# A change to a kernel

A Trainium2 kernel in Tile. Each change is traced through the code before it is run; then its result is given, and at the end why.

## The inputs

From the reference program:

~~~python
D_MODEL = 1024
BATCH = 1
SEQ = 512
DEPTH = 2
CTX_LEN = 256
GRID_W = 64
N_MIXERS = 4
MLP_HIDDEN = 4 * D_MODEL
N_MOD = 6
NORM_EPS = 1e-6
NEG_INF = -1e30
ATTN_HEADS = 16
ATTN_KV_HEADS = 4
ATTN_GROUP = ATTN_HEADS // ATTN_KV_HEADS
HEAD_DIM = D_MODEL // ATTN_HEADS
WINDOW = 128
ATTN_BLOCK = 128
ROPE_BASE = 10000.0
ROPE_AXIS_DIM = HEAD_DIM // 2
ROPE_FREQS = ROPE_AXIS_DIM // 2
GLA_HEADS = 4
GLA_KEY_DIM = D_MODEL // 2
GLA_VAL_DIM = D_MODEL
GLA_DK = GLA_KEY_DIM // GLA_HEADS
GLA_DV = GLA_VAL_DIM // GLA_HEADS
GLA_GATE_RANK = 16
GLA_TAU = 16.0
SCAN_CHUNK = 64
RWKV_HEAD_SIZE = 64
RWKV_HEADS = D_MODEL // RWKV_HEAD_SIZE
RWKV_DECAY_RANK = 64
RWKV_AAA_RANK = 64
RWKV_GATE_RANK = 128
RWKV_LN_EPS = 64e-5
L2_EPS = 1e-12
HGRN_EXPAND = 128
HGRN_HEADS = D_MODEL // HGRN_EXPAND
HGRN_FORGET_DIM = HGRN_HEADS * HGRN_EXPAND
HGRN_IN_DIM = D_MODEL // HGRN_HEADS
N_ATTN_LAYERS = (DEPTH + 3) // N_MIXERS
N_GLA_LAYERS = (DEPTH + 2) // N_MIXERS
DEPTH_2 = 1
CHUNK = 64
def setup_inputs(seed=0):
    out = dict(first_inputs(seed))
    for name, value in second_inputs(seed + 1).items():
        if name != "x":
            out[name + "_2"] = value
    return out
def setup_inputs(seed=0):
    import zlib
    import numpy as np
    out = dict(_drawn_inputs(seed))
    spreads = {}
    factors = {'g_post_mix': 3.098,
     'g_pre_mlp': 3.933,
     'g_post_mlp': 3.417,
     'attn_sink': 8.0,
     'gla_g_norm': 5.267,
     'mix_norm_gain_2': 5.508,
     'b_gate_2': 8.0,
     'q_gain_2': 8.0,
     'k_gain_2': 8.0,
     'rel_bias_2': 7.785,
     'ssm_lambda_re_2': 188.592,
     'ssm_lambda_im_2': 10.226,
     'ssm_log_step_2': 3.302,
     'ssm_b_re_2': 23.326,
     'ssm_b_im_2': 21.641,
     'ssm_c_re_2': 23.464,
     'ssm_c_im_2': 23.508,
     'b_glu_2': 36.629,
     'group_bias_2': 64.0,
     'expert_bias_2': 64.0,
     'ffn_norm_gain_2': 8.0}
    for name, (base, spread) in spreads.items():
        noise = np.random.default_rng([zlib.crc32(name.encode()), seed]).standard_normal(out[name].shape)
        drawn = base * np.exp(spread * noise) if base else spread * noise
        out[name] = jnp.asarray(drawn.astype(out[name].dtype))
    for name, factor in factors.items():
        out[name] = (out[name] * factor).astype(out[name].dtype)
    return out
~~~

## The kernel

This version passes the check below. Parts that the changes do not touch are left out, as marked.

~~~python
import math
from contextlib import ExitStack
import numpy as np
import concourse.bass as bass
import concourse.tile as tile
from concourse import mybir
from concourse.masks import make_identity
F32 = mybir.dt.float32
F32R = mybir.dt.float32r
BF = mybir.dt.bfloat16
I32 = mybir.dt.int32
U32 = mybir.dt.uint32
# ... lines 13 to 16 left out
P = 128
D = 1024
KC = 8
# ... lines 20 to 23 left out
def _unit_in(w, c=256):
    k, n = w.shape
    return np.ascontiguousarray(
        w.reshape(k // P, P, n // c, c).transpose(2, 1, 0, 3).reshape(n // c, P, -1))
def _unit_out(w):
    k, n = w.shape
    return np.ascontiguousarray(
        w.reshape(k // 256, 2, P, n).transpose(0, 2, 1, 3).reshape(k // 256, P, -1))
def _cols(v):
    return np.ascontiguousarray(v.reshape(-1, P).T)
def _rope_tables():
    inv = (10000.0 ** (-np.arange(16, dtype=np.float32) * 2.0 / 32)).astype(np.float32)
    pos = np.arange(L)
    ang = np.stack([(pos // 64).astype(np.float32)[:, None] * inv,
                    (pos % 64).astype(np.float32)[:, None] * inv], axis=1)
    cos, sin = np.cos(ang).astype(np.float32), np.sin(ang).astype(np.float32)
    t = np.zeros((2, P, L), np.float32)
# ... lines 41 to 46 left out
class Small:
    def __init__(self):
        self.parts, self.at, self.n = [], {}, 0
    def add(self, name, a):
        a = np.ascontiguousarray(a, np.float32).reshape(P, -1)
# ... lines 52 to 54 left out
    def array(self):
        return np.concatenate(self.parts, axis=1)
def prep(i):
    o = {}
    g = lambda n: np.asarray(i[n], np.float32)
    s = Small()
    o["x"] = g("x")[0].reshape(4, P, D)
    o["ctx"] = g("ctx")[0].reshape(2, P, D)
    cc = np.zeros((P, KC, 2), np.float32)
    cc[:, :, 0] = g("c")[0].reshape(KC, P).T
# ... lines 65 to 76 stand in the diff
        for half in range(2):
            h = (2 * (t // 4) + half) * 4 + t % 4
            perm += list(range(h * 64, h * 64 + 64))
    o["w_o0"] = _unit_out(g("attn_w_o")[0][perm])
    o["w_in2"] = _unit_in(g("w_in_2")[0])
    o["w_glu"] = _unit_in(g("w_glu_2")[0], 512)
    wb = g("w_branch_2")[0]
    o["w_br"] = np.concatenate([_unit_in(wb[:512], 512), _unit_in(wb[512:], 512)])
    o["w_out2"] = _unit_out(g("w_out_2")[0])
    rows = np.arange(P)[:, None] - (np.arange(512)[None, :] - 384)
    o["rel"] = np.ascontiguousarray(g("rel_bias_2")[0][:, np.clip(rows, -63, 256) + 63])
    gp = lambda a: np.ascontiguousarray(
        a.reshape((16, 2, 64) + a.shape[2:]).transpose((1, 2, 0) + tuple(range(3, a.ndim + 1))).reshape((P, 16) + a.shape[2:]))
    o["ssm_b"] = np.stack([gp(g("ssm_b_re_2")[0]), gp(g("ssm_b_im_2")[0])], axis=1)
    o["ssm_c"] = np.stack([gp(g("ssm_c_re_2")[0].transpose(0, 2, 1)), gp(g("ssm_c_im_2")[0].transpose(0, 2, 1))], axis=1)
    s.add("ssm_lre", gp(g("ssm_lambda_re_2")[0]))
    s.add("ssm_lim", gp(g("ssm_lambda_im_2")[0]))
    s.add("ssm_ls", gp(np.broadcast_to(g("ssm_log_step_2")[0][:, None], (32, 64))))
# ... lines 95 to 98 left out
    s.add("q_gain", np.broadcast_to(g("q_gain_2")[0], (P, 64)))
    s.add("k_gain", np.broadcast_to(g("k_gain_2")[0], (P, 64)))
    wgu = np.concatenate([g("w_e_gate_2")[0], g("w_e_up_2")[0]], axis=2)
    wgu = wgu.reshape(16, 2, 4, P, 512).transpose(0, 1, 3, 2, 4).reshape(16, 2, P, 2048)
    wd = g("w_e_down_2")[0].reshape(16, 1, 2, P, D).transpose(0, 1, 3, 2, 4).reshape(16, 1, P, 2048)
    o["w_e"] = np.concatenate([wgu, wd], axis=1)
    wr = np.concatenate([g("w_group_router_2")[0], g("w_expert_router_2")[0]], axis=1)
    o["w_router"] = np.ascontiguousarray(wr.reshape(KC, P, 20).transpose(1, 0, 2))
    s.add("r_bias", np.broadcast_to(np.concatenate([g("group_bias_2")[0], g("expert_bias_2")[0]]), (P, 20)))
    o["ffn_gain"] = g("ffn_norm_gain_2")[0]
    s.add("ffn_gain", _cols(g("ffn_norm_gain_2")[0]))
    o["gla_in"] = _unit_in(g("gla_w_in")[0])
    o["w_o1"] = _unit_out(g("gla_w_o")[0])
    o["gla_down"] = np.ascontiguousarray(
        g("gla_w_gate_down")[0].reshape(2, KC, P, 16).transpose(2, 1, 0, 3)).reshape(P, KC, 32)
    o["gla_down"] = np.ascontiguousarray(np.concatenate([o["gla_down"]] * 3, axis=2))
    up = np.zeros((P, 2, 512), np.float32)
# ... lines 116 to 121 left out
    s.add("sink", np.broadcast_to(g("attn_sink")[0], (P, 16)))
# ... lines 123 to 125 left out
class Kern:
    def __init__(self, tc, A, at):
        self.tc, self.nc, self.A, self.at = tc, tc.nc, A, at
        self.stack = ExitStack()
        e = self.stack.enter_context
# ... lines 131 to 142 left out
        self.identb = self.c.tile([P, P], BF, name="identb")
# ... lines 144 to 146 left out
        self.sides = {"left": "left", "right": "right"}
        self.mhalf = self.c.tile([P, 4], F32, name="mhalf")
        nc.vector.memset(self.mhalf, -0.5)
    def right(self, name, bufs=1):
        return self.tc.tile_pool(name=name, bufs=bufs, side=self.sides["right"])
    def left(self, name, bufs=1):
        return self.tc.tile_pool(name=name, bufs=bufs, side=self.sides["left"])
    def opened(self, pool):
        st = ExitStack()
        return st.enter_context(pool), st
    def scratch(self, side="right"):
        st = ExitStack()
        self.s = st.enter_context(self.tc.tile_pool(name="scratch", bufs=1, side=side))
        return st
    def residual(self, ctx):
        lat = self.stack.enter_context(self.left("xl"))
        return [(lat if i < 4 else ctx).tile([P, D], F32, name=self.nm("x")) for i in range(6)]
    def sm(self, name):
        a, n = self.at[name]
        return self.small[:, a:a + n]
    def nm(self, s):
        self.n += 1
        return f"{s}_{self.n}"
    def raw(self, ap, tag="raw"):
        r = self.w.tile([P, 2048], F32, tag=tag, name=self.nm("raw"))
        self.loaded = self.nc.sync.dma_start(r, ap).ins
        return r
    def unit(self, ap, r=None, to=None, after=None, pool=False):
        r = self.raw(ap) if r is None else r
        hi, lo = to or (self.w.tile([P, 2048], F32R, tag="w" + x, name=self.nm("w" + x)) for x in ("hi", "lo"))
# ... lines 177 to 201 left out
    def rsqrt(self, ss, n, dim):
# ... lines 203 to 210 left out
        for _ in range(3):
# ... lines 212 to 215 left out
    def sumsq(self, x, n=D):
        ss = self.tiny(1)
        junk = self.s.tile([P, D], BF, tag="junk", name=self.nm("junk"))
        self.nc.scalar.activation(junk[:, :n], x, AF.Square, accum_out=ss)
        return ss
    def prenorm(self, x, scale, shift, h, col, wide=True, dv=0, pool=False):
        nc = self.nc
        hi, lo = h
        r = self.rsqrt(self.sumsq(x), 1, D)
        xn = self.s.tile([P, D], F32, tag="xn", name=self.nm("xn"))
        scaled = nc.vector.tensor_scalar(xn, x, r, None, op0=ALU.mult).ins
        f = self.s.tile([P, KC, P], F32, tag="h", name=self.nm("h"))
        if wide:
            b = self.bank2().rearrange("p (k t) -> p k t", k=KC)
            bs = [b[:, k, :] for k in range(KC)]
        else:
            bs = [b[:, k * P:k * P + P] for b in (self.bank(), self.bank()) for k in range(4)]
        for k, b in enumerate(bs):
            nc.tensor.transpose(b, xn[:, k * P:(k + 1) * P], self.ident)
        for k, b in enumerate(bs):
            if k < dv:
# ... lines 237 to 248 left out
    def postnorm(self, x, y, gate, pool=True):
        nc = self.nc
        ss2 = self.tiny(2)
        w = D // len(y)
        for n, b in enumerate(y):
            junk = self.s.tile([P, D], BF, tag="junk", name=self.nm("junk"))
            nc.scalar.activation(junk[:, :w], b, AF.Square, accum_out=ss2[:, n:n + 1])
# ... lines 256 to 259 left out
        r = self.rsqrt(ss, 1, D)
        if len(y) == 1:
            if not pool:
                nc.vector.scalar_tensor_tensor(y[0], y[0], r, gate, op0=ALU.mult, op1=ALU.mult)
                nc.vector.tensor_add(x, x, y[0])
                return
            nc.gpsimd.tensor_mul(y[0], y[0], gate)
            nc.vector.scalar_tensor_tensor(x, y[0], r, x, op0=ALU.mult, op1=ALU.add)
            return
        for n, b in enumerate(y):
            d = slice(n * w, n * w + w)
            t = self.s.tile([P, D], F32, tag="pn", name=self.nm("pn"))[:, d]
            nc.vector.scalar_tensor_tensor(t, b, r, gate[:, d], op0=ALU.mult, op1=ALU.mult)
            nc.vector.tensor_add(x[:, d], x[:, d], t)
    def mod_init(self):
        nc = self.nc
        self.csil = self.c.tile([P, KC, 32], F32, name="csil")
        nc.vector.memset(self.csil, 0.0)
        nc.scalar.activation(self.csil[:, :, 0:2], self.sm("c").rearrange("p (k b) -> p k b", b=2), AF.Silu)
        self.modT = [self.c.tile([P, 48, 2], F32, name=f"modT{l}") for l in range(2)]
        self.aff = {}
    def mod_half(self, pool, l, m, half, tag="rows", raws=("raw", "raw"), own=None):
        nc = self.nc
        b = self.bank()
        for u in range(2):
            w = self.A[f"w_mod{l}"][4 * m + 2 * half + u]
            if own:
                r = own.tile([P, 2048], F32, tag="mraw", name=self.nm("raw"), bufs=4)
                nc.sync.dma_start(r, w)
            else:
                r = self.raw(w, raws[u])
            for kk in range(2):
                for st in range(4):
                    kc = 4 * kk + st
                    nc.tensor.matmul(b[32 * st:32 * st + 32, u * 256:u * 256 + 256], self.csil[:, kc, :],
                                     r[:, kc * 256:kc * 256 + 256], start=kk == 0, stop=kk == 1,
                                     skip_group_check=True)
        rows = pool.tile([P, 4, P], F32, tag=tag, name=self.nm("rows"), bufs=1)
        nc.scalar.copy(rows, b.rearrange("p (k t) -> p k t", k=4))
        b = self.bank()
        for k in range(4):
            nc.tensor.transpose(b[:, k * P:k * P + P], rows[:, k], self.ident)
        c0 = 8 * m + 4 * half
        v = b.rearrange("p (k s r) -> p k r s", k=4, s=4)[:, :, 0:2, :]
        nc.vector.tensor_reduce(self.modT[l][:, c0:c0 + 4, :], v, axis=AX.X, op=ALU.add)
# ... lines 305 to 310 stand in the diff
        if (l, which) not in self.aff:
            self.aff[l, which] = [self.c.tile([P, 2, KC], F32, name=self.nm("aff")) for _ in range(2)]
        sc, sh = self.aff[l, which]
        gp = self.sm(f"g_pre_{which}{l}")
        at = lambda m: slice(8 * m + ks.start, 8 * m + ks.stop)
        for b in range(2):
            nc.vector.scalar_tensor_tensor(sc[:, b, ks], self.modT[l][:, at(m0 + 1), b], 1.0, gp[:, ks],
                                           op0=ALU.add, op1=ALU.mult)
            nc.vector.tensor_copy(sh[:, b, ks], self.modT[l][:, at(m0), b])
        return sc, sh
    def mod_gate(self, l, which, b, pool):
        nc = self.nc
        m = 2 if which == "mix" else 5
        v = self.tiny(KC)
        nc.vector.tensor_mul(v, self.modT[l][:, 8 * m:8 * m + 8, b], self.sm(f"g_post_{which}{l}"))
        out = pool.tile([P, D], F32, tag=f"gate{b}", name=self.nm("gate"))
        ps = self.bank2()
        for k in range(KC):
            nc.tensor.matmul(ps[:, k * P:k * P + P], v[:, k:k + 1].to_broadcast([P, P]), self.ident,
# ... lines 330 to 332 left out
    def inproj(self, hs, unit, m, outs, kcs=KC):
        wh, wl = unit
        n = wh.shape[1] // kcs
        for kc in range(kcs):
            c = slice(kc * n + m * P, kc * n + m * P + P)
            self.mm3s(outs, wh[:, c], wl[:, c], [h[0][:, kc, :] for h in hs], [h[1][:, kc, :] for h in hs],
# ... lines 339 to 359 left out
def first_norm(K, h):
    nc, A = K.nc, K.A
    hi, lo = h
    K.mod_init()
    with K.left("start") as sp, K.scratch():
        xT = sp.tile([P, KC, NCTX + L], F32, name="xT")
        xs = []
        for i in range(6):
            xs.append(sp.tile([P, D], F32, tag="xi", name=K.nm("x"), bufs=6))
            nc.sync.dma_start(xs[i], A["ctx"][i] if i < 2 else A["x"][i - 2])
        def turned(i, x):
            r = K.rsqrt(K.sumsq(x), 1, D)
            nc.vector.tensor_scalar(x, x, r, None, op0=ALU.mult)
            b = K.bank2().rearrange("p (k t) -> p k t", k=KC)
            for kc in range(KC):
                nc.tensor.transpose(b[:, kc, :], x[:, kc * P:(kc + 1) * P], K.ident)
            nc.scalar.copy(xT[:, :, i * P:i * P + P], b)
# ... lines 377 to 385 left out
        for half in range(2):
            for m in (1, 0):
                K.mod_half(sp, 0, m, half, own=sp)
            raw = K.raw(A["w_qkv"][4 + half])
            sc, sh = K.mod_affine(0, "mix", slice(4 * half, 4 * half + 4))
            for i in range(0 if half else 6):
                turned(i, xs[i])
            for kc in range(4 * half, 4 * half + 4):
                affine(kc)
                if kc % 4 == 0:
                    units.append(K.unit(None, raw))
    return units
def layer0_attn(K):
    tc, nc, A = K.tc, K.nc, K.A
    st = ExitStack()
    rp = st.enter_context(K.right("rope"))
    rope = rp.tile([P, 2, L], F32, name="rope")
    hp = st.enter_context(K.right("h0"))
    h0 = K.pair(hp, "h0", [P, KC, NCTX + L])
# ... lines 405 to 408 left out
    with ExitStack() as left:
        qp = left.enter_context(tc.tile_pool(name="qkv", bufs=1))
        Q = [qp.tile([P, NCTX + L], F32R, name=K.nm("Q")) for _ in range(16)]
        KH = [qp.tile([P, NCTX + L], F32R, name=K.nm("KH")) for _ in range(4)]
        KL = [qp.tile([P, NCTX + L], F32R, name=K.nm("KL")) for _ in range(4)]
        V = qp.tile([P, 6, 256], F32, name="v")
        mask = qp.tile([P, 2, P], BF, name="mask")
# ... lines 416 to 420 left out
        sk = qp.tile([P, 3, 16], BF, name="sk")
        sr = qp.tile([P, 16], F32, name="sr")
        sink3 = qp.tile([3, 16], BF, name="sink3")
        one3 = qp.tile([3, P], BF, name="one3")
        nc.vector.memset(one3, 1.0)
        nc.vector.tensor_copy(sk[:, 0], K.sm("sink"))
        nc.vector.tensor_sub(sr, K.sm("sink"), sk[:, 0])
# ... lines 428 to 432 left out
        with st:
            swap = [(i + 16) % 32 for i in range(32)]
            def qk_chunk(u, m, isq):
# ... lines 436 to 441 left out
                nc.vector.stream_shuffle(t, b[:, 512:], swap)
# ... lines 443 to 464 left out
                    for a, s, o in ((0, lo_, hi_), (1, hi_, lo_)):
                        q = Q[4 * c + 2 * m + a]
                        nc.scalar.copy(q[s], r[s])
                        nc.vector.tensor_sub(q[o], r[s], q[s].bitcast(F32))
        K.ctx_pool, K.ctx_close = K.opened(K.right("xc"))
        K.opool = ExitStack()
# ... lines 471 to 478 stand in the diff
                bl = qb - 2
                w0, w1 = (max(bl - 1, 0), min(bl + 1, 3)) if lat else (0, -1)
                nl = (w1 - w0 + 1) * P
                a0 = 512 - nl
                n = nl + NCTX + 1
                qs = slice(qb * P, qb * P + P)
                nmx, den = K.tiny(4), K.tiny(4)
                pr = []
                if lat and j % 2 == 0:
                    three = K.w.tile([P, 2048], F32, tag="wlo", name=K.nm("p3"))[:, :1926]
                    three = three.rearrange("p (g n) -> p g n", g=3)
                for g in range(4):
# ... lines 491 to 514 left out
                    nc.gpsimd.tensor_mul(p[:, :n - 1], p[:, :n - 1], den[:, g:g + 1].to_broadcast([P, n - 1]))
                    pr.append(p)
                    yield
                done.append((qb, j, pr, den, [2 + w for w in range(w0, w1 + 1)] + [0, 1]))
            def values(*two):
                qb, j, _, _, tiles = two[0]
                nt = len(tiles)
                O = K.bank()
                for c, kt in enumerate(tiles):
                    if c % 2 == 0:
                        n_t[0] += n_t[0] > 0
                        if n_t[0] % 3:
                            w = K.w.tile([P, 2048], F32, tag="whi", name=K.nm("pt"))
# ... lines 528 to 530 left out
                    for i, (_, _, pr, _, _) in enumerate(two):
                        T = K.bank()
                        for g in range(4):
                            nc.tensor.transpose(T[:, g * P:g * P + P], pr[g][:, c * P:c * P + P], K.ident)
                        x = (c % 2 * 2 + i) * 512
                        ts.append(w[:, x:x + 512])
                        if i:
                            nc.vector.tensor_copy(ts[i], T)
                        else:
                            nc.scalar.copy(ts[i], T)
# ... lines 541 to 544 left out
                    if c < nt - 1:
                        yield
# ... lines 547 to 554 left out
            for x in range(12):
                qb, jj = ctx.pop(0) if x % 3 == 2 else lat.pop(0)
                for i in range(2):
                    for n, _ in enumerate(scores(qb, 2 * jj + i)):
                        if n != 1:
                            next(last, None)
                        if n == 1 and (x > 8 or i == 0) and mods:
                            K.mod_half(ap, *mods.pop(0))
                for _ in last:
                    pass
                last = values(*done[-2:])
            n_t[0] = 0
            for _ in last:
# ... lines 568 to 574 stand in the diff
    with K.tc.tile_pool(name="wres", bufs=1, side=K.sides[side]) as wp:
        def split(i, o, t):
            oh = wp.tile([P, KC, P], F32R, tag="oh", name=K.nm("oh"), bufs=2)
            ol = wp.tile([P, KC, P], F32R, tag="ol", name=K.nm("ol"), bufs=2)
            for kcs, x in o if isinstance(o, list) else [(slice(0, KC), o)]:
                nc.scalar.copy(oh[:, kcs], x[:, :, t * P:t * P + P])
                nc.vector.tensor_sub(ol[:, kcs], x[:, :, t * P:t * P + P], oh[:, kcs].bitcast(F32))
            return oh, ol
        us = [pre[u] if pre else K.unit(w_units[u]) for u in range(2)]
        now = split(*tiles[0])
        for u in range(2, 4):
            r = K.raw(w_units[u])
            hi, lo = (wp.tile([P, 2048], F32R, name=K.nm("wr")) for _ in range(2))
# ... lines 588 to 594 left out
        for x, (i, _, _) in enumerate(tiles):
            oh, ol = now
            bs = [K.bank(), K.bank()]
            if halves and x == len(tiles) - 1:
                for n, b in enumerate(bs):
# ... lines 600 to 602 left out
                finish(*last)
                last = i, bs
                break
            for kc in range(KC):
                wh, wl = us[kc // 2]
                n = [slice(0, 512), slice(512, 1024)]
                K.mm3s(bs, oh[:, kc, :], ol[:, kc, :], [wh[:, kc % 2, x] for x in n],
                       [wl[:, kc % 2, x] for x in n], kc == 0, kc == KC - 1)
                if kc == 0 and x + 1 < len(tiles):
                    now = split(*tiles[x + 1])
                if last and kc == cut:
# ... lines 614 to 620 stand in the diff
    where = [(g, t) for g, n in enumerate(nts) for t in range(n)]
    with tc.tile_pool(name="mlp", bufs=1, side=side) as mp, tc.tile_pool(name="mlph", bufs=4, side=side) as hp:
        acc = [mp.tile([P, D], F32, name=K.nm("acc")) for _ in range(ntile)]
        hid = {}
        def squares(pairs, parts):
            for g, c, n, out in parts:
                hh, hl = (x[:, c:c + n] for x in pairs[g])
                f = hp.tile([P, nts[g] * P], F32, tag=f"hf{g}", name=K.nm("hf"), bufs=1)[:, :n]
# ... lines 629 to 632 left out
        hpair = lambda: [K.pair(hp, f"hid{g}", [P, n * P]) for g, n in enumerate(nts)]
        product = lambda u, m, parts: K.inproj([[x[:, :, c:c + n] for x in hs[g]] for g, c, n, _ in parts], u, m,
                                               [p[3] for p in parts])
        def front():
            cut = [(0, 0, 256), (0, 256, 256)] if split else [(g, 0, n * P) for g, n in enumerate(nts)]
            us = [K.unit(A[f"w_mlp_in{l}"][b]) for b in range(2)]
            todo = []
            for b in range(2):
                hid[b] = []
                for m in range(2):
                    if b == 0:
                        outs = [K.bank()[:, :n] for _, _, n in cut]
                    else:
                        ps = K.bank2()
                        outs = [ps[:, i * 512:i * 512 + n] for i, (_, _, n) in enumerate(cut)]
# ... lines 648 to 655 left out
        def first(b):
            u = K.unit(A[f"w_mlp_in{l}"][b])
            hid[b] = []
            for m in range(2):
                ps = K.bank2()
                parts = [(g, 0, n * P, ps[:, g * 512:g * 512 + n * P]) for g, n in enumerate(nts)]
# ... lines 662 to 664 left out
        def second(blocks):
            us = [K.unit(A[f"w_mlp_out{l}"][b]) for b in blocks]
            if blocks[-1] == NB - 1:
                swap()
            ks = [(b, m) for b in blocks for m in range(2)]
            for i, (g, t) in enumerate(where):
                d = slice(t * P, t * P + P)
                bs = [K.bank(), K.bank()]
                for x, (b, m) in enumerate(ks):
                    hh, hl = hid[b][m][g]
                    wh, wl = us[b - blocks[0]]
                    n = [slice(m * D, m * D + 512), slice(m * D + 512, m * D + D)]
                    K.mm3s(bs, hh[:, d], hl[:, d], [wh[:, x] for x in n], [wl[:, x] for x in n],
                           x == 0, x == len(ks) - 1)
                for n in range(2):
                    a = acc[i][:, n * 512:n * 512 + 512]
                    if blocks[0] == 0:
                        nc.scalar.copy(a, bs[n])
                    else:
                        nc.vector.tensor_add(a, a, bs[n])
                if blocks[-1] == NB - 1 and i:
                    finish(i - 1, [acc[i - 1]])
            if blocks[-1] == NB - 1:
                finish(i, [acc[i]])
        front()
        for b in range(1, NB):
            if b > 1:
# ... lines 692 to 702 stand in the diff
    A = K.A
# ... lines 704 to 710 stand in the diff
    pre = lambda i, sc, sh, wide=True, dv=0, pool=False: K.prenorm(X[i], sc[:, i // 4], sh[:, i // 4], h[i // 4], i % 4 * P, wide, dv, pool)
    with K.scratch(), K.right("gate") as gp:
        gates = []
        def finish(i, bs):
            if not gates:
                gates.extend(K.mod_gate(0, "mix", b, gp) for b in range(2))
            K.postnorm(X[i], bs, gates[i // 4])
            if i < 4:
                pre(i, sc, sh, dv=0, pool=i < 3)
# ... lines 720 to 722 left out
        out_full(K, A["w_o0"], [(i, ol, i) for i in range(4)] + [(4 + i, oc, i) for i in range(2)], finish,
                 pre=w_o, loaded=loads)
    K.opool.close()
    h[1] = K.pair(h_close.enter_context(K.left("h1c")), "hc", [P, KC, NCTX])
    with K.scratch(), K.right("gate") as gp:
        for i in (4, 5):
# ... lines 729 to 734 stand in the diff
            hcp, K.hc_close = K.opened(K.left("h2c"))
# ... lines 736 to 743 stand in the diff
    tc, nc, A = K.tc, K.nc, K.A
    v, a, mm = nc.vector, nc.scalar, nc.tensor.matmul
    s = 1.0 / 16.0
    K.opool = ExitStack()
    qk = K.opool.enter_context(K.right("glaqk"))
    zq = qk.tile([P, 4, L], F32, name="zq")
    zk = qk.tile([P, 4, NCTX + L], F32, name="zk")
    st = ExitStack()
    zp = st.enter_context(K.right("gla"))
    zv = zp.tile([P, 6, D], F32, name="zv")
    zd = zp.tile([P, NCTX + L], F32R, name="zd")
    wu = zp.tile([P, 2, 512], F32R, name="wu")
    def v_units(*cs):
        us = [K.unit(A["gla_in"][4 + c]) for c in cs]
        for t in (2, 3, 4, 5, 0, 1):
            bs = [K.bank()[:, :256] for _ in cs]
            K.natproj(hc if t < 2 else hl, t if t < 2 else t - 2, us, bs)
            for c, b in zip(cs, bs):
                a.copy(zv[:, t, c * 256:c * 256 + 256], b)
    with K.right("glaw") as wp:
        v_units(0, 1)
        wf = wp.tile([P, 2, 512], F32, name="wu_f")
        wh = wp.tile([P, 2, 512], F32R, name="wu_h")
        nc.scalar.dma_start(wf, A["gla_up"])
        less = wp.tile([P, 1], F32, name="less")
# ... lines 769 to 777 left out
        wd = [wp.tile([P, KC, 96], t, name=K.nm("wd")) for t in (F32, F32R, F32R)]
# ... lines 779 to 804 left out
    K.hc_close.close()
    pp = st.enter_context(K.right("glap", 2))
    og = pp.tile([P, 4, D], F32, name="og", bufs=1)
    gn = pp.tile([P, 256], F32, name="gla_gn", bufs=1)
    nc.scalar.dma_start(gn, A["gla_gn"][None, :].to_broadcast([P, 256]))
# ... lines 810 to 821 left out
    def decays(h):
        out = []
        for d in range(2):
# ... lines 825 to 849 left out
            v.tensor_sub(y, y, m3[:, 0, :, None].to_broadcast([P, 4, P]))
# ... lines 851 to 863 left out
    def states(h, dec):
# ... lines 865 to 869 left out
        kc_ = hp.tile([P, 4, P], F32, tag="ktc", name=K.nm("ktc"), bufs=1)
        a.copy(kc_, chunks(b))
        kt = []
        for d in range(2):
            lo, e_lm = (0, 2) if d == 0 else (1, 0)
            ke = hp.tile([P, 3, P], F32, tag=f"ke{d}", name=K.nm("ke"), bufs=1)
            v.tensor_mul(ke, chunks(dec[d][1][:, NCTX:])[:, lo:lo + 3],
                         dec[d][2][:, e_lm, lo:lo + 3, None].to_broadcast([P, 3, P]))
# ... lines 878 to 880 left out
            x = hp.tile([P, 3, P], F32, tag=f"kt{d}", name=K.nm("ktl"), bufs=1)
            a.copy(x, chunks(b)[:, :3])
            kt.append((lo, x))
        AT = hp.tile([P, 4, P], F32, tag="AT", name=K.nm("AT"))
# ... lines 885 to 889 left out
        v.tensor_mul(AT, chunks(Af), dbl[:, None, :].to_broadcast([P, 4, P]))
        v.copy_predicated(AT, upi[:, None, :].to_broadcast([P, 4, P]), chunks(Ab))
# ... lines 892 to 897 left out
        S = hp.tile([P, 2, 256], F32, tag="S0", name=K.nm("S"))
# ... lines 899 to 901 left out
        for n in range(4):
            if n < 3:
                b = K.bank()
            for d in range(2):
                c = n if d == 0 else 3 - n
                ST[d][c] = S[d]
                if n < 3:
                    mm(half(b, d), kt[d][1][:, c - kt[d][0]], zv[:, 2 + c, vs], start=True, stop=True)
                    S2 = hp.tile([P, 256], F32, tag=f"S{d}{n}", name=K.nm("S"))
# ... lines 911 to 913 left out
        for d in range(2):
            x = chunks(dec[d][0])
            v.tensor_mul(x, x, dec[d][2][:, 2 * d, :, None].to_broadcast([P, 4, P]))
            qs.append(x)
        return AT, ST, qs
    def output(h, AT, ST, qs):
# ... lines 920 to 922 left out
        for c in range(4):
# ... lines 924 to 927 left out
            junk = hp.tile([P, 256], BF, tag="jk", name=K.nm("jk"))
            a.activation(junk, o, AF.Square, accum_out=ss[:, c:c + 1])
        r = K.rsqrt(ss, 4, 256)
        ys = []
        for c in range(4):
            y = hp.tile([P, 256], F32, tag="y", name=K.nm("y"), bufs=4)
            v.scalar_tensor_tensor(y, O[:, c * 256:c * 256 + 256], r[:, c:c + 1], og[:, c, vs],
                                   op0=ALU.mult, op1=ALU.mult)
            ys.append(y)
        return h, ys
    def turn(h, ys):
        for t, dst in ((0, zq[:, h, :]), (1, zk[:, h, NCTX:])):
            b = K.bank()
# ... lines 941 to 947 stand in the diff
    for c in range(2):
        for m in range(2):
            b = K.bank()
            K.inproj([hl], u, m, [b])
            a.activation(zq[:, 2 * c + m, :], b, AF.Copy, scale=128 ** -0.5)
        u = K.unit(A["gla_in"][(1, 8)[c]])
# ... lines 954 to 960 left out
    K.h_close.close()
    hp = st.enter_context(K.right("glah", 2))
    dbl = hp.tile([P, P], F32, name="dbl", bufs=1)
    v.tensor_scalar(dbl, K.ident, 1.0, None, op0=ALU.add)
    upper = hp.tile([P, P], F32, name="upper", bufs=1)
# ... lines 966 to 968 left out
    upi = hp.tile([P, P], I32, name="upi", bufs=1)
    v.tensor_copy(upi, upper)
    S, Y = {}, {}
    for h in range(6):
        if h < 4:
            S[h] = states(h, dec[h])
        if h == 0:
            zero = K.tiny(1)
            v.tensor_scalar(zero, dec[3][1][2][:, 0, 0:1], 0.0, None, op0=ALU.mult)
            for t in range(4):
# ... lines 979 to 986 stand in the diff
            turn(*Y[h - 2])
    st.close()
    K.mod_affine(1, "mlp")
    return [(slice(2 * h + i, 2 * h + 2 * n - 1 + i, 2), x[:, h:h + n])
            for h, n in ((0, 3), (3, 1)) for i, x in ((0, zq), (1, zk[:, :, NCTX:]))]
def layer1(K, X, h, ssm):
    oT = layer1_mix(K, *h)
    sc, sh = K.aff[1, "mlp"]
    hp, h_close = K.opened(K.left("h3"))
    h3 = K.pair(hp, "hl", [P, KC, L])
    with K.scratch(), K.right("gate") as gp:
        gates = []
        def finish(i, bs):
            if not gates:
                gates.append(K.mod_gate(1, "mix", 0, gp))
            K.postnorm(X[i], bs, gates[0])
            K.prenorm(X[i], sc[:, 0], sh[:, 0], h3, i * P, dv=3 if i > 1 else 0, pool=i < 1)
        out_full(K, K.A["w_o1"], [(i, oT, i) for i in range(4)], finish)
    K.opool.close()
    h = []
    with K.scratch(), K.right("gate") as gp:
        gates2 = []
        def swap():
            gates2.append(K.mod_gate(1, "mlp", 0, gp))
            t_close.close()
            h_close.close()
            ssm.ahead(K.A["w_in2"])
            hp, K.h_close = K.opened(K.left("h4"))
            h.extend(K.pair(hp, "hl", [P, KC, L]))
        def finish2(i, y):
            K.postnorm(X[i], y, gates2[0], i not in (0, 1, 3))
            K.prenorm(X[i], K.sm("mix_gain"), None, h, i * P, dv=2, pool=i < 3)
        tp, t_close = K.opened(K.left("ssmt"))
        mlp(K, 1, [h3], [4], finish2, swap, "right", True, ssm.constants(tp))
    return h
class SSM:
    def __init__(self, K):
        self.K = K
# ... lines 1025 to 1028 left out
    def constants(self, tp):
        K = self.K
        nc, v, a = K.nc, K.nc.vector, K.nc.scalar
        tn = lambda *s: tp.tile([P] + list(s), F32, name=K.nm("st"), bufs=1)
        mul, add, sub = v.tensor_mul, v.tensor_add, v.tensor_sub
# ... lines 1034 to 1041 left out
        step, x, r, c, k, t, u = (tn(16) for _ in range(7))
# ... lines 1043 to 1062 left out
        yield
# ... lines 1064 to 1068 left out
        for n in range(1, 8):
# ... lines 1070 to 1075 left out
            if n == 4:
                yield
# ... lines 1078 to 1091 left out
        yield
        Bb = tn(2, 16, 16)
        w, z = tn(16, 16), tn(16, 16)
        frb, fib = (f[:, :, None].to_broadcast([P, 16, 16]) for f in (fr, fi))
# ... lines 1096 to 1109 left out
        yield
        pw = lambda T, k0, k1: T[:, k0:k1].rearrange("p k i -> p i k")[:, :, :, None].to_broadcast([P, 16, k1 - k0, 16])
        cb = lambda T, n: T[:, :, None, :].to_broadcast([P, 16, n, 16])
        w = tn(16, 9, 16)
        W = w[:, :, 0:8]
        for part in range(2):
            F = tp.tile([P, 16, 8, 16], F32, tag="ssm_F", name=K.nm("F"), bufs=1)
            mul(F, pw(QR, 0, 8), cb(Bb[:, part], 8))
            yield
            mul(W, pw(QI, 0, 8), cb(Bb[:, 1 - part], 8))
            yield
            (sub if part == 0 else add)(F, F, W)
            for q in range(4):
# ... lines 1123 to 1128 left out
                if q % 2:
                    yield
        G = tn(2, 16, 9, 16)
        mul(G[:, 0], pw(PR, 0, 9), cb(C[:, 0], 9))
        yield
        mul(w, pw(PI, 0, 9), cb(C[:, 1], 9))
        yield
        sub(G[:, 0], G[:, 0], w)
        yield
        mul(G[:, 1], pw(PI, 0, 9), cb(C[:, 0], 9))
        yield
        mul(w, pw(PR, 0, 9), cb(C[:, 1], 9))
        yield
# ... lines 1142 to 1144 left out
        yield
# ... lines 1146 to 1161 left out
        for q in range(4):
            v.scalar_tensor_tensor(kk[:, q, 0:16], same, K.sm("ssm_d")[:, q:q + 1], kk[:, q, 0:16], op0=ALU.mult,
# ... lines 1164 to 1166 left out
        nc.gpsimd.dma_start(self.k.rearrange("c g l x -> c g (l x)")[:, :, 0:112],
                            zero[:16, None, :].to_broadcast([16, 32, 112]))
# ... lines 1169 to 1172 left out
        K = self.K
# ... lines 1174 to 1197 left out
    def states(self, zp):
        v, Z = self.K.nc.vector, self.Z
        for j in range(1, 63):
            w = zp.tile([P, 2, 2, 16], F32, tag="ssm_t", name=self.K.nm("t"), bufs=2)
            v.tensor_mul(w, Z[:, j, :, None, :].to_broadcast([P, 2, 2, 16]), self.a8)
            v.tensor_add(Z[:, j + 1], Z[:, j + 1], w[:, 0])
            v.tensor_add(Z[:, j + 1], Z[:, j + 1], w[:, 1])
    def ahead(self, W):
        K = self.K
        yp, self.close = K.opened(K.left("b2y"))
# ... lines 1208 to 1210 left out
        self.sz, self.sz_close = K.opened(K.left("b2s"))
        UT = self.sz.tile([P, 32, 64], F32R, tag="ssm_ut", name="w_u7l")
        flat = lambda x: x.rearrange("p a l -> p (a l)")
        self.us = [K.unit(W[6 + i], to=[flat(x) for x in t], pool=i == 0) for i, t in enumerate((self.ya, (zT, UT)))]
# ... lines 1215 to 1224 left out
    def outputs(self, sp, Q, zT):
        K, Z, UT, G, W3 = self.K, self.Z, self.UT, self.G, self.W3
        nc, a, mm = K.nc, K.nc.scalar, K.nc.tensor.matmul
        b = [K.bank() for _ in range(2)]
# ... lines 1229 to 1251 left out
def block2_mix(K, X, hl, ssm, out):
    tc, nc, A = K.tc, K.nc, K.A
# ... lines 1254 to 1258 left out
    with ExitStack() as left:
        left.push(ssm.close)
        ya, zT = ssm.ya, ssm.yp.tile([P, 4, L], F32, tag="zT", name="zT")
        sz, sz_close = ssm.sz, ssm.sz_close
        zp, z_close = K.opened(K.left("b2"))
# ... lines 1264 to 1266 left out
        with K.right("b2t", 2) as pp, K.right("b2i") as ip:
            qg = pp.tile([P, 64], F32, name="qg", bufs=1)
            v.tensor_scalar(qg, K.sm("q_gain"), 0.125, None, op0=ALU.mult)
            def u_units(*cs):
                us = ssm.us
                for t in range(4):
                    bs = [K.bank()[:, :256] for _ in cs]
# ... lines 1274 to 1278 left out
            def qk_unit(c, after=None):
                w = K.unit(W[c], after=after)
                raw = pp.tile([P, 4, 4, 64], F32, tag="qr", name=K.nm("qr"))
# ... lines 1282 to 1338 left out
        with K.right("at2", 2) as ap:
# ... lines 1340 to 1370 left out
            def values(*two):
# ... lines 1372 to 1376 left out
                for kt in range(4):
                    d = slice(kt * P, 512)
                    pt = ap.tile([P, 2, 512], F32, tag="pt", name=K.nm("pt"))
                    for i, (h, pr, _) in enumerate(two):
                        T = Tbank[i]
# ... lines 1382 to 1416 left out
        K.sides = {"left": "left", "right": "right"}
        K.opool = ExitStack()
# ... lines 1419 to 1442 left out
        with K.left("ssmr", 2) as sp:
# ... lines 1444 to 1446 left out
            for c in range(2):
                w = K.unit(A["w_br"][c])
                for m in range(4):
# ... lines 1450 to 1452 left out
                    if c and m in (2, 3):
                        ssm.outputs(sp, m - 2, zT)
                        turned = parts(m - 2)
# ... lines 1456 to 1490 left out
class Moe:
    CAP = 128
    EXTRA, MOST = 3, 7
    def __init__(self, K, out):
        self.K, self.out = K, out
        nc, v, gp = K.nc, K.nc.vector, K.nc.gpsimd
# ... lines 1497 to 1499 left out
        self.wp = self.st.enter_context(K.left("moew"))
# ... lines 1501 to 1505 left out
        gp.iota(self.slots, pattern=[[1, P]], base=0, channel_multiplier=0, allow_small_or_imprecise_dtypes=True)
        self.xs = one("xs", [P, MOST])
        gp.iota(self.xs, pattern=[[1, MOST]], base=0, channel_multiplier=0, allow_small_or_imprecise_dtypes=True)
        self.pref = one("pref", [P, 4])
        gp.iota(self.pref, pattern=[[-1, 4]], base=4, channel_multiplier=0, allow_small_or_imprecise_dtypes=True)
# ... lines 1511 to 1517 left out
        self.before = one("before", [P, P], BF)
        gp.memset(self.before, 1.0)
        gp.affine_select(self.before, self.before, pattern=[[1, P]], compare_op=ALU.is_gt, fill=0.0, base=0,
                         channel_multiplier=-1)
# ... lines 1522 to 1536 left out
        self.raws, self.sent, self.his, self.xs_ = {}, [], [], []
        self.places = [(self.wp, self.NA), (K.w, 2)]
        self.behind = mybir.DependencyInfo(mybir.DependencyClass.Sync, mybir.DependencyReason.DATA)
        self.after = mybir.DependencyInfo(mybir.DependencyClass.NoSync, mybir.DependencyReason.DATA)
# ... lines 1541 to 1554 left out
            self.ring.append(pool.tile([P, 2048], F32, tag="raw", name=self.K.nm("raw"), bufs=bufs))
# ... lines 1556 to 1566 left out
        self.raws[e, u] = r
    def row(self, x, t):
        K = self.K
# ... lines 1570 to 1589 left out
        K, one = self.K, self.one
# ... lines 1591 to 1715 left out
        K = self.K
# ... lines 1717 to 1727 left out
    def split(self, r):
        K = self.K
        if self.nhi < 3:
            pool = self.more if self.nhi == 2 else K.w
            self.his.append([pool.tile([P, 2048], F32R, tag=t, name=K.nm(t)) for t in ("whi", "wlo")])
# ... lines 1733 to 1741 left out
        K = self.K
# ... lines 1743 to 1755 left out
        K = self.K
# ... lines 1757 to 1764 left out
    def down(self, g, unit, y, at):
        K = self.K
        b = K.bank2()
        bs = [b[:, :512], b[:, 512:]]
# ... lines 1769 to 1773 left out
        K.nc.gpsimd.indirect_dma_start(out=self.out, out_offset=at, in_=y, in_offset=None, compute_op=ALU.add,
                                       bounds_check=L - 1, oob_is_err=False)
    def finish(self, X):
        K = self.K
        nc, tc, A = K.nc, K.tc, K.A
# ... lines 1779 to 1840 left out
    K = Kern(tc, A, at)
# ... lines 1842 to 1844 left out
    K.sides = {"left": "right", "right": "left"}
    block2_mix(K, X, h, ssm, out).finish(X)
    K.stack.close()
def kernel(**inputs):
# ... lines 1849 to 1852 left out
    arrays, A = {}, {}
    for name, a in laid.items():
        a = np.ascontiguousarray(a)
        arrays[f"in_{name}_dram"] = a
        A[name] = nc.dram_tensor(f"in_{name}_dram", a.shape, mybir.dt.from_np(a.dtype), kind="ExternalInput").ap()
# ... lines 1858 to 1862 left out
~~~

## The check

Each version is built for the chip and then run in the instruction-level simulator with its race detector on. The run must end, and the outputs must be finite and agree with the reference within bounds. A version can fail by a data race, a semaphore race, a deadlock, NaN or inf, wrong values, a read of memory that it has not written, or a refusal by the build. The simulator fills memory that was never written with NaN and refuses most reads of bytes that still belong to an earlier tile. Tile gives a tile its slot at its first write; tiles of one tag take their slots in the order in which the code first writes them, while other ready work may be reordered; a deadlock over slots is found when the kernel is built.

## Change 1, to the kernel above

~~~diff
--- before.py
+++ after.py
@@ -65,12 +65,15 @@
     cc[:, :, 1] = g("c_ctx").reshape(KC, P).T
     s.add("c", cc)
     for l in range(2):
-        o[f"w_mod{l}"] = _unit_in(g("w_mod")[l])
         s.add(f"b_mod{l}", _cols(g("b_mod")[l]))
         for n in ("g_pre_mix", "g_post_mix", "g_pre_mlp", "g_post_mlp"):
             s.add(f"{n}{l}", _cols(g(n)[l]))
         o[f"w_mlp_in{l}"] = _unit_in(g("w_mlp_in")[l])
         o[f"w_mlp_out{l}"] = _unit_out(g("w_mlp_out")[l])
+    o["w_mod0"] = _unit_in(g("w_mod")[0][:, :5 * D])
+    turned = lambda w: np.ascontiguousarray(w.T).reshape(-1, P, D)
+    o["w_modT"] = np.concatenate([turned(g("w_mod")[0][:, 5 * D:]), turned(g("w_mod")[1])])
+    o["cc"] = np.stack([g("c")[0], g("c_ctx")])
     o["w_qkv"] = _unit_in(g("attn_w_qkv")[0])
     perm = []
     for t in range(8):
@@ -305,6 +308,29 @@
         bm = self.sm(f"b_mod{l}")[:, c0:c0 + 4]
         nc.vector.tensor_add(self.modT[l][:, c0:c0 + 4, :], self.modT[l][:, c0:c0 + 4, :],
                              bm[:, :, None].to_broadcast([P, 4, 2]))
+    def mod_dots(self, gp, wp):
+        nc, v = self.nc, self.nc.vector
+        cb = [gp.tile([P, D], F32, tag=f"gate{b}", name=self.nm("cb")) for b in range(2)]
+        for b in range(2):
+            nc.scalar.dma_start(cb[b], self.A["cc"][b:b + 1, :].to_broadcast([P, D]))
+            nc.scalar.activation(cb[b], cb[b], AF.Silu)
+        n = 0
+        for l, m in [(0, 5)] + [(1, m) for m in range(6)]:
+            bs = range(2 if l == 0 or m < 2 else 1)
+            to = self.modT[l][:, 8 * m:8 * m + 8]
+            for k in range(8):
+                w = wp.tile([P, D], F32, tag="mw", name=self.nm("mw"), bufs=3)
+                nc.gpsimd.dma_start(w, self.A["w_modT"][n])
+                n += 1
+                for b in bs:
+                    junk = self.s.tile([P, D], BF, tag="junk", name=self.nm("junk"))
+                    v.tensor_tensor_reduce(junk, w, cb[b], 1.0, 0.0, ALU.mult, ALU.add, to[:, k, b:b + 1])
+                if k == 7:
+                    to = to[:, :, 0:len(bs)]
+                    v.tensor_add(to, to, self.sm(f"b_mod{l}")[:, 8 * m:8 * m + 8, None].to_broadcast([P, 8, len(bs)]))
+                    if (l, m) == (1, 1):
+                        self.mod_affine(1, "mix")
+                yield
     def mod_affine(self, l, which, ks=slice(0, KC)):
         nc = self.nc
         m0 = 0 if which == "mix" else 3
@@ -471,8 +497,7 @@
         op = K.opool.enter_context(K.right("oT"))
         oc = op.tile([P, KC, NCTX], F32, name="oTc")
         ol = op.tile([P, KC, L], F32, name="oTl")
-        mods = [(0, m, x) for m in (2, 3, 4, 5) for x in range(2)]
-        mods += [(1, m, x) for m in (1, 0) for x in range(2)]
+        mods = [(0, m, x) for m in (2, 3, 4) for x in range(2)]
         with K.right("att", 2) as ap:
             def scores(qb, j):
                 lat = qb >= 2
@@ -568,7 +593,6 @@
                 pass
             w_o = [K.unit(A["w_o0"][u]) for u in range(2)]
             K.mod_affine(0, "mlp")
-            K.mod_affine(1, "mix")
     return oc, ol, w_o
 def out_full(K, w_units, tiles, finish, side="right", pre=(), cut=KC - 1, loaded=None, halves=False):
     nc = K.nc
@@ -614,7 +638,7 @@
                     finish(*last)
             last = i, bs
         finish(*last)
-def mlp(K, l, hs, nts, finish, swap, side, split=False, filler=None):
+def mlp(K, l, hs, nts, finish, swap, side, split=False, filler=None, steps=2):
     tc, nc, A = K.tc, K.nc, K.A
     NB = 16
     ntile = sum(nts)
@@ -692,11 +716,11 @@
                 first(b)
             if b < NB - 1:
                 second([b - 1])
-            if filler and b == 1:
+            if l and b == 1:
                 z = hp.tile([P, nts[0] * P], F32, tag="hf0", name=K.nm("hf"), bufs=1)
                 nc.vector.memset(z[:, 0:1], 0.0)
                 K.anchor = z[:, 0:1]
-            for _ in range(2 if filler else 0):
+            for _ in range(steps):
                 next(filler, None)
         second([NB - 2, NB - 1])
 def layer0(K):
@@ -704,7 +728,6 @@
     oc, ol, w_o = layer0_attn(K)
     X = K.residual(K.ctx_pool)
     sc, sh = K.aff[0, "mlp"]
-    sc1, sh1 = K.aff[1, "mix"]
     h = [None, None]
     hp, h_close = K.opened(K.left("h1l"))
     h[0] = K.pair(hp, "hl", [P, KC, L])
@@ -729,6 +752,7 @@
             pre(i, sc, sh, False)
         gates2 = []
         def swap():
+            mw_close.close()
             gates2.extend(K.mod_gate(0, "mlp", b, gp) for b in range(2))
             h_close.close()
             hp, K.h_close = K.opened(K.left("h2l"))
@@ -736,8 +760,9 @@
             h[:] = [K.pair(hp, "hl", [P, KC, L]), K.pair(hcp, "hc", [P, KC, NCTX])]
         def finish2(i, y):
             K.postnorm(X[i], y, gates2[i // 4])
-            pre(i, sc1, sh1, dv=2, pool=i < 4)
-        mlp(K, 0, list(h), [4, 2], finish2, swap, "right")
+            pre(i, *K.aff[1, "mix"], dv=2, pool=i < 4)
+        mw, mw_close = K.opened(K.left("mw"))
+        mlp(K, 0, list(h), [4, 2], finish2, swap, "right", filler=K.mod_dots(gp, mw), steps=4)
     K.ctx_close.close()
     return X[:4], h
 def layer1_mix(K, hl, hc):
@@ -941,7 +966,6 @@
             for c in range(4):
                 nc.tensor.transpose(b[:, c * P:c * P + P], ys[c][:, t * P:t * P + P], K.ident)
             a.copy(dst, b)
-    mods = [(1, m, x) for m in (2, 4, 3, 5) for x in range(2)]
     dec = {}
     tc.keep_in_program_order(a.preload_act_table_set("natural_log_exp_and_others"))
     u = K.unit(A["gla_in"][0])
@@ -979,8 +1003,6 @@
                 a.activation(og[:, t, :], og[:, t, :], AF.Silu, bias=zero)
                 o = og[:, t, :].rearrange("p (h x) -> p h x", h=4)
                 v.tensor_mul(o, o, gn[:, None, :].to_broadcast([P, 4, 256]))
-        for i in range((2, 2, 1, 1, 1, 1)[h]):
-            K.mod_half(hp, *mods.pop(0), tag="ktc", raws=(("whi", "wlo"), ("raw", "raw"))[i])
         if 1 <= h < 5:
             Y[h - 1] = output(h - 1, *S[h - 1])
         if h >= 2:
~~~

### Trace

1. The diff, hunk by hunk.
- `prep`: `w_mod0` keeps the first 5·D columns, `w_mod1` goes, and `w_modT` and `cc` are new DRAM inputs.
- `mod_dots`: new generator. It uses tags `gate0`, `gate1` in `gp`, tag `mw` (3 buffers), scratch `junk`, and columns of `modT`.
- `layer0_attn`: `mods` falls to `(0, 2..4)`, and the affine for (1, mix) leaves.
- `mlp`: gains `steps=2`; the anchor test becomes `if l and b == 1`.
- `layer0`: `sc1, sh1` go, `finish2` reads `K.aff[1, "mix"]`, and a left pool `mw` opens before `mlp` and closes in `swap`.
- `layer1_mix`: its `mods` list and the `mod_half` calls go.

2. Does any `w_mod0` index fall outside? 5·1024/256 = 20 units exist. `mod_half` reads `4 * m + 2 * half + u`; the largest is m=4, half=1, u=1: 19. Layer 0 m = 0 and 1 come from `first_norm`, and 2, 3, 4 from `mods`. With six entries, the guard `and mods` empties the list: the loop offers 12 calls for x ≤ 8 with i=0 and x > 8 with both (9 + 6 = 15). In bounds. All calls with l=1 are removed, so the missing `w_mod1` is never looked up in the printed lines.

3. Is the layout of `w_modT` right? The transpose of columns [1024] for m=5 gives 8 blocks `[128, 1024]`, then 48 blocks for layer 1: 56. Block k, row p is column 128·k+p, which belongs at `modT[p, 8m+k]`; `to[:, k, b:b + 1]` is that place. `_cols` lays the bias the same way. `cc[b]` is broadcast over partitions and passed through Silu, so the dot over 1024 elements is the wanted product.

4. Does the generator finish before its results are read? Yields: 7 groups × 8 = 56. `for b in range(1, NB)` makes 15 trips of 4: 60 `next` calls. Trip b=1 does n=0..3; b=2 finishes (0,5) with n=7; b=6 finishes (1,1) with n=23 and calls `mod_affine(1, "mix")`; b=14 does n=52..55; b=15 only exhausts it. `second([14, 15])` follows, with `swap` and `finish2`. So `mod_gate(0, "mlp", b, gp)` reads columns 40..47 written for both b, and `K.aff[1, "mix"]` exists when `finish2` asks for it.

5. Tags and pools. `cb[b]` holds `gate{b}`, then `mod_gate` asks for the same tag. With the default single buffer, the later gate waits for the last dot reading `cb`. That dot depends on nothing in the gate, so no cycle. `mw` rotates three slots: each DMA waits for the dots three tiles earlier. `mw_close.close()` precedes `h_close.close()`, and `mw` was opened after `h1l` and `h1c` on the left, so closure is last in, first out.

6. Does the extra 12288 bytes fit? Visible parts while layer 0 `mlp` runs: xl 16384, xc 8192, h1l 32768, h1c 16384, scratch about 10240, gate 8192, acc 24576, hid 16384 + 8192, hf 2048 + 1024. These are 144384 bytes. If `w` holds two each of raw, whi and wlo (the `places` pair gives two raws), it adds 49152: 193536, and with `mw` 205824. The Trainium skill gives about 208 KiB usable, 212992 bytes. That leaves 7168 for constants, whose lines are left out. Visible constants (csil 1024, modT 768, identities 768, small about 2 KB) come under that. Tight, not shown to overflow.

7. Operands of the reduction: `junk` BF, `w` and `cb` in SBUF from partition 0, accumulator `to[:, k, b:b + 1]` F32. Both inputs start in quadrant 0, so the two-quadrant hang the Trainium skill describes on the Vector page does not apply. The sum is written in F32; only `junk` is BF and nothing reads it. The builder's own checks for this instruction are not visible.

8. Which columns of `modT[1]` are written now? `bs = range(2 if l == 0 or m < 2 else 1)`: for l=1, m=0 and 1 write b=0 and b=1; m = 2, 3, 4 and 5 write b=0 only. The bias addition is cut the same way: `to = to[:, :, 0:len(bs)]`. `mod_init` makes `modT` by `self.c.tile([P, 48, 2], ...)`; its memset is for `csil` only. The old `mod_half` wrote `modT[l][:, c0:c0 + 4, :]`, both b, for every m, and those calls are gone for layer 1. So `modT[1][:, 16:48, 1]` has no writer.

9. Does anything read those columns? `mod_gate(1, "mix", 0, gp)` and `mod_gate(1, "mlp", 0, gp)` read b=0 only. `K.mod_affine(1, "mlp")` at the end of `layer1_mix` stays, and its loop is `for b in range(2):`. With m0=3 it reads `modT[1][:, at(4), b]`, columns 32..39, and `modT[1][:, at(3), b]`, columns 24..31. At b=0 they hold step 3's values. At b=1 the `scalar_tensor_tensor` and the `tensor_copy` read bytes that nothing wrote.

10. Could the bytes be valid otherwise? `modT` lives in the constant pool `self.c`, held throughout, so no later tile lends it data; they hold the fill, NaN. Does the NaN reach the output? `sc[:, 1]` and `sh[:, 1]` become NaN, but `layer1` uses `sc[:, 0], sh[:, 0]`. The output would stay finite; the fault is the read itself, and NaN written to `aff` on the way.

11. Other places: `if l and b == 1` gives the same anchor as before; layer 1 passes a filler with default 2 steps. Removing `mod_half` with tag `ktc` leaves only `kc_` on that tag, with no wait depending on the removed tile.

12. Weighing. Counts, layout, tags and closing order hold; space is tight but not shown to fail. The read in `mod_affine(1, "mlp")` at b=1 happens on every schedule, from columns the new loop skips. The forecast is a read of memory never written; NaN on the way is the second reading of the same fault. A pass is possible only if such a harmless read is tolerated.

Verdict before the run: it reads memory that it has not written, or goes out of bounds (chance of passing: 9 in 100).

### Result

The version read memory that it had not written, or went out of bounds.

~~~text
RuntimeError: Attempt to read data for sbuf tensor modT1_96 (id: 15) accessed memory that's uninitialized
~~~

## Trying a fix

Steps 8 to 10 found this fault: `modT1_96` is `self.modT[1]`, whose columns 24 to 39 at b=1 `mod_dots` leaves unwritten and `mod_affine(1, "mlp")` reads. Layer 1 uses only `sc[:, 0]` and `sh[:, 0]`, so the repair limits that one loop to b=0.

~~~diff
--- before.py
+++ after.py
@@ -340,5 +340,5 @@
         gp = self.sm(f"g_pre_{which}{l}")
         at = lambda m: slice(8 * m + ks.start, 8 * m + ks.stop)
-        for b in range(2):
+        for b in range(1 if (l, which) == (1, "mlp") else 2):
             nc.vector.scalar_tensor_tensor(sc[:, b, ks], self.modT[l][:, at(m0 + 1), b], 1.0, gp[:, ks],
                                            op0=ALU.add, op1=ALU.mult)
~~~

The affine for (1, mlp) now reads `modT[1]` only at b=0, which `mod_dots` writes for every m. The other affines keep both values of b, and their columns are written for both. `mod_gate` for layer 1 is called with b=0. No tile or space changes, and the build had already succeeded. The remaining risk is a numeric fault after the old stop, which the layout argument of step 3 makes unlikely. Chance of passing: 88 in 100.

The patched version passed the check.

The run confirms that the loop over b=1 was the whole fault under this check; the patched version was not run on a chip. The patch cures it: the affine no longer reads the columns that the dots skip. It gives up only the b=1 half of that affine, which `layer1` never uses, and no overlap. Widening `bs` for m = 3 and 4 would also serve, at the cost of 16 more dots.

## Why change 1 failed

By the check's rule, a read like this one, of memory that was never written, is refused, even where nothing uses the result. Before the change the `mod_half` calls wrote both b for every m, which covered this loop. On a chip the bytes would be whatever was there: both layer 1 gates also take b=0, so by the printed code only the checker objects (not run on a chip).

The trace in hindsight. The forecast was right. Steps 8 and 9 decided it.

One false count stands in step 2: "the loop offers 12 calls for x ≤ 8 with i=0". It is 9 there, plus 6 for x above 8, which is the 15 the same sentence ends with; six entries still fit.

The run got past the build, which closes step 6's space doubt, where raw buffers and small constants were estimated from left-out lines, and step 7's doubt about builder checks on the reduction. The NaN in `aff` that step 10 described was not reached, as the run stopped at the read; the patched version no longer computes those entries.

To carry over. When a change computes only the slices of a shared table that are needed, compare its written range with every remaining reader's full loop range, including readers whose results are then discarded.
